# A change to a kernel

A Trainium2 kernel in raw Bass. Each change is traced through the code before it is run; then its result is given, and at the end why.

## The inputs

From the reference program:

~~~python
D_MODEL = 1024
BATCH = 1
SEQ = 512
DEPTH = 2
HEAD_DIM = 64
N_Q_HEADS = 8
N_KV_HEADS = 2
GQA_GROUP = N_Q_HEADS // N_KV_HEADS
ATTN_WIDTH = N_Q_HEADS * HEAD_DIM
KV_WIDTH = N_KV_HEADS * HEAD_DIM
N_CONV_GROUPS = 8
CONV_WIDTH = N_CONV_GROUPS * HEAD_DIM
MIX_WIDTH = ATTN_WIDTH + CONV_WIDTH
CONV_K = 3
WINDOW = 128
BLOCK = 128
D_FF = 2816
NORM_EPS = 1e-6
Q_END = ATTN_WIDTH
K_END = Q_END + KV_WIDTH
V_END = K_END + KV_WIDTH
CB_END = V_END + CONV_WIDTH
CC_END = CB_END + CONV_WIDTH
CH_END = CC_END + CONV_WIDTH
IN_WIDTH = CH_END
DEPTH_2 = 1
CONV_CH = D_MODEL // 2
CONV_WIDTH_2 = 31
MLA_HEADS = 8
QK_NOPE = D_MODEL // 16
QK_ROPE = D_MODEL // 32
V_DIM = D_MODEL // 16
Q_LORA = 3 * D_MODEL // 8
KV_LORA = D_MODEL // 4
N_BRANCH = 2
IN_COLS = 2 * CONV_CH + Q_LORA + KV_LORA + QK_ROPE + N_BRANCH * D_MODEL
MEM_LEN = 256
X_HEADS = 4
X_HEAD_DIM = D_MODEL // 8
D_FF_2 = 4 * D_MODEL
Q_BLOCK = 128
ROPE_THETA = 10000.0
EPS = 1e-6
_drawn_inputs = setup_inputs
def setup_inputs(seed=0):
    out = dict(first_inputs(seed))
    for name, value in second_inputs(seed + 1).items():
        if name != "x":
            out[name + "_2"] = value
    return out
def setup_inputs(seed=0):
    import zlib
    import numpy as np
    out = dict(_drawn_inputs(seed))
    spreads = {}
    factors = {'attn_sink': 4.452,
     'norm_mix_g_2': 6.8,
     'conv_b_2': 4.358,
     'conv_ln_g_2': 7.323,
     'conv_ln_b_2': 8.0,
     'q_norm_g_2': 8.0,
     'kv_norm_g_2': 8.0,
     'norm_xattn_g_2': 8.0,
     'norm_mem_g_2': 8.0,
     'norm_mlp_g_2': 10.12,
     'final_norm_g_2': 8.003}
    for name, (base, spread) in spreads.items():
        noise = np.random.default_rng([zlib.crc32(name.encode()), seed]).standard_normal(out[name].shape)
        drawn = base * np.exp(spread * noise) if base else spread * noise
        out[name] = __import__('jax').numpy.asarray(drawn.astype(out[name].dtype))
    for name, factor in factors.items():
        out[name] = (out[name] * factor).astype(out[name].dtype)
    return out
~~~

## The kernel

This version passes the check below. Parts that the changes do not touch are left out, as marked.

~~~python
from collections import namedtuple
from contextlib import ExitStack
import concourse.bass as bass
from concourse import mybir
P = 128
ALU = mybir.AluOpType
ACT = mybir.ActivationFunctionType
AX = mybir.AxisListType
F32 = mybir.dt.float32
F32R = mybir.dt.float32r
ds = bass.ds
RING = 4
AHEAD = 3
UNIT = 8 * P
LANDED = 64
MASKED = 1e30
def build(nc, t, out):
    S, D = t["x"].shape[1:]
    L, _, FF = t["ffn1_wg"].shape
    KC = D // P
# ... lines 21 to 27 left out
    CC = CW // P
# ... lines 29 to 37 left out
    QC, KVC = QL // P, KVL // P
# ... lines 39 to 45 left out
    FP = FF2 // P // 2
# ... lines 47 to 54 left out
    QT = S // 2
# ... lines 56 to 77 left out
    NETS = [net_of(nf) for nf in range(2 * L)]
    MPLAIN, MHT = 8, HT + 2
    MGROUPS = [(0, 6), (6, 12), (12, 18), (18, 24), (24, 2 * FP)]
    MFAST = (2 * FP - MPLAIN) // 2
# ... lines 82 to 84 left out
    MSIDES = {(w, i): MUNITS[2 * w + 1 + i] for w in range(-1, MFAST) for i in range(2) if w >= 0 or i}
    ctx = ExitStack()
    with ctx:
        def sem(name):
            return ctx.enter_context(nc.semaphore(name))
        LINE, ROW = 64, 512
# ... lines 91 to 94 left out
        def sb(name, cols, dt=F32, off=None, rows=P):
            if off is None:
                off = -(-at[0] // LINE) * LINE
                at[0] = off + cols * 4
            return nc.alloc_sbuf_tensor_at(name, [rows, cols], dt, offset=off)
        ident = sb("ident", P)
        ones = sb("ones", P)
        mask = sb("mask", P)
        st = sb("st", 4 * 8)
        st2 = sb("st2", 32)
        fin = sb("fin", 2 * TB)
# ... lines 106 to 113 stand in the diff
        P2_AT = at[0]
        inv = sb("inv", S)
        acc = sb("acc", S)
        sqt = sb("sqt", S)
        var = sb("var", S)
        inv6 = sb("inv6", S)
        tw = sb("tw", 4 * S, off=acc.manual_sbuf_range[0])
        acch = sb("acch", S, F32R, off=inv6.manual_sbuf_range[0])
# ... lines 122 to 124 left out
        identr = sb("identr", P, F32R)
# ... lines 126 to 128 left out
        cvec = sb("cvec", 3 * CC)
# ... lines 130 to 133 left out
        first_inv = sb("first_inv", S)
# ... lines 135 to 140 left out
        hid12l = sb("hid12l", S, F32R, off=first_inv.manual_sbuf_range[0])
        rows2 = dist[:, 0:P]
        rows3 = dist[:, P:2 * P]
        tmp = [sb(f"tmp{i}", S) for i in range(4)]
        hid13h = sb("hid13h", S, F32R, off=tmp[0].manual_sbuf_range[0])
        hid13l = sb("hid13l", S, F32R, off=tmp[2].manual_sbuf_range[0])
        aligned(ROW)
        region = at[0]
# ... lines 149 to 165 stand in the diff
        sq0 = sb("sq0", KC * S, off=top - KC * S * 4)
        at[0] = region
        yhi = sb("yhi", KC * S, F32R)
        ylo = sb("ylo", KC * S, F32R)
# ... lines 170 to 237 left out
        bank = [ctx.enter_context(nc.psum_tensor(f"bank{i}", [P, 512], F32)) for i in range(3)]
        psS = ctx.enter_context(nc.psum_tensor("psS", [P, 1024], F32))
        psT = ctx.enter_context(nc.psum_tensor("psT", [P, 1024], F32))
# ... lines 241 to 261 left out
        s_used = sem("weights_used")
# ... lines 263 to 281 left out
        s_gs = sem("gate_scaled")
# ... lines 283 to 386 left out
        m_r = sem("mlp_relu_done")
# ... lines 388 to 404 left out
        k_pe = sem("fast_product_done")
        k_sn = sem("fast_partial_copied")
        k_ev = sem("fast_quarter_evicted")
        s_out = [sem(f"out_written{i}") for i in range(2)]
        FFN_UNITS = [net.last_at + KC for net in NETS]
        ADDS = (len(NETS[0].groups) - 1) * KC
# ... lines 411 to 426 left out
        C_XO = C_X3 + len(ORDER3)
        C_MLP = C_XO + KC // 2
        WINDOWS_AT = MPLAIN + 1
        MLAST_AT = WINDOWS_AT + 4 * MFAST
        assert (C_MLP + WINDOWS_AT) % RING == 0
        SIDE_SLOTS = (2, 3)
        FIRST_G, FIRST_ADD = sum(net.fast for net in NETS), 2 * L * ADDS
# ... lines 434 to 467 left out
        def chunk(buf, c, lo=0, n=S):
            return buf[:, c * S + lo:c * S + lo + n]
# ... lines 470 to 491 left out
        def _(sp):
# ... lines 493 to 503 left out
            def ffn(c0, q0, l, nf, wg, wu, wd):
                net = NETS[nf]
                PLAIN, FAST, GROUPS, SIDES, LAST_AT = net.plain, net.fast, net.groups, net.sides, net.last_at
                def down_rows(u, grp, m):
                    load(c0 + u, q0, cols(wd, l, GROUPS[grp][0], GROUPS[grp][1], m * P))
                def side_rows(w, i):
# ... lines 510 to 516 left out
                    for grp, m in chunks:
                        ks = [k for g_, m_, k in unit if m_ == m]
                        k0 = GROUPS[grp][0] + ks[0]
# ... lines 520 to 641 left out
            def mlp_side_rows(w, i):
# ... lines 643 to 648 left out
                for j, (grp, m) in enumerate(chunks):
                    ks = [k for g_, m_, k in MSIDES[w, i] if (g_, m_) == (grp, m)]
                    k0 = MGROUPS[grp][0] + ks[0]
# ... lines 652 to 678 left out
        def _(pe):
            def unit(c, q, dest, tiles, rhs_hi, rhs_lo, start=True, stop=True, ready=None):
                pe.wait_ge(s_split, q + (c + 1 + RING))
                for k in range(tiles):
                    if ready is not None:
                        ready(k)
                    a, b_ = wcols(whi, c, k), wcols(wlo, c, k)
# ... lines 686 to 754 left out
            def ffn(c0, q0, N, nf, sum_at):
                fb = nf * FC
                net = NETS[nf]
                PLAIN, FAST, GROUPS, SIDES, LAST_AT, G0 = net.plain, net.fast, net.groups, net.sides, net.last_at, net.first_g
                tiles_in = net.tiles_in
                def pair(q, f, first):
                    for p in range(2):
# ... lines 762 to 766 left out
                        else:
                            if not first and p == 0:
                                pe.wait_ge(s_gs, f - 1)
# ... lines 770 to 775 left out
                            unit_by_terms(c + 1, q, b(up_b[p][:, :]), N, False)
                        else:
                            unit(c + 1, q, b(up_b[p][:, :]), KC, *xk())
                        if first and p == 0 and sum_at == 1:
# ... lines 780 to 797 stand in the diff
                            if grp or m >= 2:
                                pe.wait_ge(k_xa, nf * ADDS + grp * KC + m - 1)
                            elif m == 0:
                                pe.wait_ge(s_gs, fb + 2 * PLAIN)
# ... lines 802 to 804 left out
                        at_h, last = (GROUPS[grp][0] + k) % HT, k == tiles_in(grp) - 1
                        pe.matmul(dest, whi[:, a:a + P], chunk(hhi, at_h), start=k == 0, stop=False)
                        pe.matmul(dest, whi[:, a:a + P], chunk(hlo, at_h), start=False, stop=False)
                        mm = pe.matmul(dest, wlo[:, a:a + P], chunk(hhi, at_h), start=False, stop=last)
# ... lines 809 to 844 stand in the diff
                    n, f0 = tiles_in(-1), GROUPS[-1][0]
                    for k in range(k0, k1):
                        pe.matmul(down_b[m % 2], wcols(whi, c0 + LAST_AT + m, k), chunk(hhi, (f0 + k) % HT), start=k == 0, stop=False)
                        pe.matmul(down_b[m % 2], wcols(whi, c0 + LAST_AT + m, k), chunk(hlo, (f0 + k) % HT), start=False, stop=False)
                        mm = pe.matmul(down_b[m % 2], wcols(wlo, c0 + LAST_AT + m, k), chunk(hhi, (f0 + k) % HT), start=False, stop=k == n - 1)
                    if k1 == n:
                        mm.then_inc(s_used, 1)
                for w in range(PLAIN):
                    pair(q0 + 4 * w, fb + 2 * w, w == 0)
# ... lines 854 to 860 stand in the diff
                        pe.wait_ge(s_split, q0 + (c0 + LAST_AT + m + 1 + RING))
                        last_down(m, k0, k1)
                for m in range(2, KC):
                    pe.wait_ge(s_x, (N + 1) * KC + m - 1)
                    pe.wait_ge(s_split, q0 + (c0 + LAST_AT + m + 1 + RING))
                    last_down(m, 0, n)
            def scores(l, s):
                blk, g = s // 2, s % 2
                n = P if blk == 0 else 2 * P
                k0 = max(blk - 1, 0) * P
# ... lines 871 to 904 left out
            def mix(l, q, N):
                c = FFN_UNITS[2 * l]
                ev = l * (6 + 3 * CC)
                for i, dest in ((0, bank[0]), (1, bank[1])):
                    for k0 in (0, 4):
                        ready = None
                        if i == 0:
                            ready = lambda k, k0=k0: pe.wait_ge(s_xl, N * KC + (k0 + k + 1))
# ... lines 913 to 944 left out
                for k0, k1 in ((0, KC - 1), (KC - 1, KC)):
                    for m in range(2):
                        pe.wait_ge(s_split, q + (c + m + 1 + RING))
                        for k in range(k0, k1):
                            if m == 0 and k >= 4:
                                pe.wait_ge(c_yl, l * CC + k - 3)
                            wh, wl = wcols(whi, c + m, k), wcols(wlo, c + m, k)
# ... lines 952 to 997 left out
            def project(h, part):
                c = unit_of("head", h)
                dest, k0, n, l0 = (bank_of[("hq", h)], 0, QC, 0) if part == "q" else (bank_of[("hk", h)], QC, KVC, QC)
                for k in range(n):
                    wh, wl = wcols(whi, c, k0 + k), wcols(wlo, c, k0 + k)
# ... lines 1003 to 1089 left out
            for i in range(TB):
                if i == TB - 1:
                    pe.wait_ge(s_i2, evicted("g", 0))
                for k in range(KVC):
                    lh, ll = chunk(lath, QC + k, i * P, P), chunk(latl, QC + k, i * P, P)
                    wh, wl = whi[:, a + k * S:a + (k + 1) * S], wlo[:, a + k * S:a + (k + 1) * S]
# ... lines 1096 to 1147 left out
            for m in range(KC):
# ... lines 1149 to 1156 left out
                for j, dest, rh, rl in ((0, mc_b[m % 2], chi, clo), (1, mg_b[m % 2], a2h, a2l)):
                    if m == 0 and j == 1:
                        pe.wait_ge(a_ol, ATT1 + MLA_STEPS)
                    for k in range(4):
                        wh, wl = wcols(whi, c, 4 * j + k), wcols(wlo, c, 4 * j + k)
# ... lines 1162 to 1235 left out
            def cross_out(m, heads):
                c, i = C_XO + m // 2, m % 2
                pe.wait_ge(s_split, c + 1 + RING)
                for k in heads:
                    pe.wait_ge(d_ol, k + 1)
                    wh, wl = wcols(whi, c, 4 * i + k), wcols(wlo, c, 4 * i + k)
# ... lines 1242 to 1291 left out
            for m in range(5, KC):
                cross_out(m, range(H3))
            mlp_b = [bank[0][:, :], bank[1][:, :], bank[2][:, :], down_b[1]]
# ... lines 1295 to 1312 stand in the diff
                    if k == 0 and r >= 3:
                        pe.wait_ge(k_xa, FIRST_ADD + r - 2)
                    elif k == 0 and r == 2:
                        pe.wait_ge(m_r, MPLAIN)
# ... lines 1317 to 1319 left out
                    hh, hl = hidden(MGROUPS[grp][0] + k)
                    pe.matmul(dest, whi[:, a:a + P], hh, start=k == 0, stop=False)
                    pe.matmul(dest, whi[:, a:a + P], hl, start=False, stop=False)
                    mm = pe.matmul(dest, wlo[:, a:a + P], hh, start=False, stop=k == mlp_tiles(grp) - 1)
# ... lines 1324 to 1359 stand in the diff
                c, (f0, f1) = C_MLP + MLAST_AT + m, MGROUPS[-1]
                for k in range(k0, k1):
                    hh, hl = hidden(f0 + k)
                    pe.matmul(down_b[m % 2], wcols(whi, c, k), hh, start=k == 0, stop=False)
                    pe.matmul(down_b[m % 2], wcols(whi, c, k), hl, start=False, stop=False)
                    mm = pe.matmul(down_b[m % 2], wcols(wlo, c, k), hh, start=False, stop=k == f1 - f0 - 1)
                if k1 == f1 - f0:
                    mm.then_inc(s_used, 1)
            for f in range(MPLAIN):
                if f == 0:
                    two_units_by_terms(C_MLP, mlp_b, FINAL1 + 2, mlp_sum)
                elif f >= 2:
                    if f >= 4:
                        pe.wait_ge(m_r, f - 3)
                    unit(C_MLP + f, 0, mlp_b[f % 4], KC, *xk())
            pe.wait_ge(s_split, C_MLP + MPLAIN + 1 + RING)
            mlp_side(-1, 1).then_inc(s_used, 1)
# ... lines 1377 to 1383 stand in the diff
                for m in range(2):
                    pe.wait_ge(s_split, C_MLP + MLAST_AT + m + 1 + RING)
                    mlp_last(m, k0, k1)
            for m in range(2, KC):
                pe.wait_ge(s_x, (FINAL1 + 3) * KC + m - 1)
                pe.wait_ge(s_split, C_MLP + MLAST_AT + m + 1 + RING)
# ... lines 1390 to 1412 left out
        def _(act):
            def split(c, q, tiles=8):
# ... lines 1415 to 1418 left out
                act.activation(whi[:, a:a + n], raw[:, a:a + n], ACT.Copy).then_inc(s_hi, 1)
# ... lines 1420 to 1429 left out
            def ffn(c0, q0, N, nf):
                fb = nf * FC
                net = NETS[nf]
                PLAIN, FAST, LAST_AT, G0 = net.plain, net.fast, net.last_at, net.first_g
                side_cols, side_ends, UNIT_TILES = net.side_cols, net.side_ends, net.unit_tiles
                QUARTERS_AT, EARLY = net.quarters_at, net.early
                def landing(c):
                    act.wait_ge(landed[slot(c)], q0 * (LANDED // RING) + LANDED * (c // RING + 1))
                def corner_hi(j):
                    c, g = c0 + 4 * (PLAIN + j), G0 + j
                    landing(c)
                    if g:
                        act.wait_ge(k_pe, 5 * g - 3)
                    act.activation(cwh[:, :], raw[:, 0:UNIT], ACT.Copy).then_inc(k_h, 1)
                def sums_hi(j, i):
                    c, g = c0 + 4 * (PLAIN + j), G0 + j
                    if i:
                        act.wait_ge(s_split, q0 + c + 1 + RING)
                    else:
                        act.wait_ge(k_t, 2 * g + 2)
                    act.wait_ge(s_used, q0 + c - RING + 1 + 2 * i)
                    act.activation(whi[:, 2 * i * UNIT:(2 * i + 1) * UNIT], tw[:, i * UNIT:(i + 1) * UNIT], ACT.Copy).then_inc(s_hi, 1)
                def whole_hi(j, i):
                    c = c0 + 4 * (PLAIN + j)
                    landing(c + 2 + i)
                    act.wait_ge(s_used, q0 + c - RING + 2 + 2 * i)
                    a, b_, n = (2 * i + 1) * UNIT, (2 + i) * UNIT, side_cols(j, i)
                    act.activation(whi[:, a:a + n], raw[:, b_:b_ + n], ACT.Copy).then_inc(s_hi, 1)
                    act.activation(wlo[:, a:a + n], raw[:, b_:b_ + n], ACT.Copy, scale=-1.0).then_inc(k_nh, 1)
                def last_hi(j):
                    c, g = c0 + 4 * (PLAIN + j), G0 + j
                    landing(c + 1)
                    if g:
                        act.wait_ge(k_pe, 5 * g)
                    act.activation(dwh[:, :], raw[:, UNIT + S:2 * UNIT], ACT.Copy).then_inc(k_h, 1)
# ... lines 1465 to 1480 left out
                def quarters_hi(i):
                    act.wait_ge(k_xs, 16 * nf + 4 * i + 4)
                    act.activation(xsh[:, i * 4 * QT:(i + 1) * 4 * QT], xsum[:, :], ACT.Copy).then_inc(k_xh, 1)
                def pair(j):
                    u, f, fi = 4 * j, fb + 2 * j, 2 * j
                    for p in range(2):
# ... lines 1487 to 1496 left out
                        act.wait_ge(s_gs, f + p + 1)
# ... lines 1498 to 1509 left out
                def fast_window(w):
                    u, g, f = 4 * (PLAIN + w), G0 + w, fb + 2 * PLAIN + w
                    on = w + 1 < FAST
                    if w:
# ... lines 1514 to 1521 stand in the diff
                    if on:
# ... lines 1523 to 1540 stand in the diff
                        ahead(u + 6)
                    act.wait_ge(s_gs, f + 1)
                    act.activation(tmp[1][:, :], tmp[1][:, :], ACT.Silu).then_inc(s_si, 1)
                    if on:
# ... lines 1545 to 1559 left out
            def mix(l, q, N):
# ... lines 1561 to 1570 left out
                for i in range(5):
# ... lines 1572 to 1574 left out
                    if i == 2:
                        act.wait_ge(s_vt, l + 1)
                        act.activation(vhi[:, :], psT[:, 0:S], ACT.Copy).then_inc(s_vh, 1)
# ... lines 1578 to 1590 left out
                for u in range(3 * CC + 1):
# ... lines 1592 to 1598 left out
                    if 0 <= u - 2 < STEPS1:
# ... lines 1600 to 1602 left out
                        act.activation(pthi[:, 0:n], psT[:, 0:n], ACT.Copy).then_inc(a_th, 1)
# ... lines 1604 to 1928 left out
            def mlp_corner_hi(j):
                c, g = C_MLP + WINDOWS_AT + 4 * j, FIRST_G + j
                mlp_landing(c)
                act.wait_ge(k_pe, 5 * g - 3)
                act.activation(cwh[:, :], raw[:, 0:UNIT], ACT.Copy).then_inc(k_h, 1)
            def mlp_sums_hi(j, i):
# ... lines 1935 to 1940 left out
                act.activation(whi[:, 2 * i * UNIT:(2 * i + 1) * UNIT], tw[:, i * UNIT:(i + 1) * UNIT], ACT.Copy).then_inc(s_hi, 1)
            def mlp_whole_hi(j, i):
# ... lines 1943 to 1945 left out
                a, b_, n = (2 * i + 1) * UNIT, (2 + i) * UNIT, len(MSIDES[j, i]) * P
                act.activation(whi[:, a:a + n], raw[:, b_:b_ + n], ACT.Copy).then_inc(s_hi, 1)
                act.activation(wlo[:, a:a + n], raw[:, b_:b_ + n], ACT.Copy, scale=-1.0).then_inc(k_nh, 1)
            def mlp_last_hi(j):
                c, g = C_MLP + WINDOWS_AT + 4 * j, FIRST_G + j
                mlp_landing(c + 1)
                act.wait_ge(k_pe, 5 * g)
                act.activation(dwh[:, :], raw[:, UNIT + S:2 * UNIT], ACT.Copy).then_inc(k_h, 1)
            def mlp_ahead(u):
                if u == MPLAIN:
                    split(C_MLP + u, 0, len(MSIDES[-1, 1]))
                elif u < MLAST_AT + KC:
                    split(C_MLP + u, 0)
# ... lines 1959 to 1965 left out
            def mlp_quarters_hi(i):
                act.wait_ge(k_xs, 16 * (2 * L) + 4 * i + 4)
                act.activation(xsh[:, i * 4 * QT:(i + 1) * 4 * QT], xsum[:, :], ACT.Copy).then_inc(k_xh, 1)
            def mlp_square(f, src, dest):
                act.wait_ge(m_r, f + 1)
# ... lines 1971 to 1973 left out
            def mlp_window(w):
                g, f = FIRST_G + w, MPLAIN + 2 * w
                on = w + 1 < MFAST
# ... lines 1977 to 2001 stand in the diff
                mlp_square(f + 1, tmp[3], tmp[3])
            for f in range(MPLAIN - 2):
                mlp_ahead(f + AHEAD)
# ... lines 2005 to 2033 left out
        def _(dve):
# ... lines 2035 to 2060 left out
            def ffn(c0, q0, N, nf):
                fb = nf * FC
                net = NETS[nf]
                PLAIN, FAST, LAST_AT, G0 = net.plain, net.fast, net.last_at, net.first_g
# ... lines 2065 to 2067 left out
                def landing(c):
                    dve.wait_ge(landed[slot(c)], q0 * (LANDED // RING) + LANDED * (c // RING + 1))
# ... lines 2070 to 2115 left out
                def quarters_lo(i):
                    dve.wait_ge(k_xh, 4 * nf + i + 1)
                    rows = slice(i * 4 * QT, (i + 1) * 4 * QT)
                    dve.tensor_tensor(xsl[:, rows], xsum[:, :], xsh[:, rows].bitcast(F32), ALU.subtract).then_inc(k_xl, 1)
                def pair(j):
                    u, f, fi = 4 * j, fb + 2 * j, 2 * j
                    c = q0 + c0 + u
                    for p in range(2):
# ... lines 2124 to 2131 left out
                        dve.tensor_tensor(tmp[p][:, :], b(gate_b[p][:, :]), inv[:, :], ALU.mult).then_inc(s_gs, 1)
# ... lines 2133 to 2142 left out
                        dve.tensor_tensor(tmp[2 + p][:, :], b(up_b[p][:, :]), inv[:, :], ALU.mult).then_inc(s_us, 1)
# ... lines 2144 to 2149 left out
                def side_adds(w, i):
                    ends = side_ends(w, i)
                    if ends:
                        dve.wait_ge(s_used, q0 + c0 + 4 * (PLAIN + w) + 2 + 2 * i)
# ... lines 2154 to 2161 left out
                def fast_window(w):
                    u, g, f = 4 * (PLAIN + w), G0 + w, fb + 2 * PLAIN + w
                    c = q0 + c0 + u
                    on = w + 1 < FAST
                    t1, t2 = quarter
# ... lines 2167 to 2174 stand in the diff
                        sums_lo(w + 1, 0)
# ... lines 2176 to 2198 stand in the diff
                    dve.tensor_tensor(tmp[3][:, :], tmp[3][:, :], tmp[1][:, :], ALU.mult).then_inc(s_h, 1)
                    if on:
                        last_lo(w + 1)
                    hidden_lo(w)
                for w in range(PLAIN):
                    pair(w)
                for w in range(FAST):
                    fast_window(w)
                side_adds(FAST - 1, 1)
                for m in range(KC):
                    ahead(LAST_AT + m + AHEAD)
                    dve.wait_ge(s_used, q0 + c0 + LAST_AT + m + 1)
# ... lines 2211 to 2227 left out
            def mix(l, q, N):
# ... lines 2229 to 2240 left out
                dve.tensor_tensor(tmp[0][:, :], bank[0][:, :], inv[:, :], ALU.mult).then_inc(s_vs, 1)
                c += 2
                for i in range(5):
# ... lines 2244 to 2249 left out
                    dve.scalar_tensor_tensor(tmp[1 + i % 2][:, :], bank[(1 + i) % 3][:, :], HD ** -0.5 if i else 1.0,
                                             inv[:, :], ALU.mult, ALU.mult).then_inc(s_qs, 1)
                    if i == 2:
                        dve.wait_ge(s_vh, l + 1)
                        dve.tensor_tensor(vlo[:, :], psT[:, 0:S], vhi[:, :].bitcast(F32), ALU.subtract).then_inc(s_vl, 1)
# ... lines 2255 to 2260 left out
                def conv_part(u, c):
# ... lines 2262 to 2267 left out
                    dve.tensor_tensor(dest[:, :], bank[u % 3][:, :], inv[:, :], ALU.mult).then_inc(c_ev, 1)
# ... lines 2269 to 2616 left out
            for m in range(KC):
                split(C_MRG + m + AHEAD, 0)
                dve.wait_ge(s_used, C_MRG + m + 1)
                t1, t2 = tmp[m % 2][:, :], tmp[2 + m % 2][:, :]
# ... lines 2621 to 2764 left out
            def mlp_corner_lo(j):
                dve.wait_ge(k_h, 2 * (FIRST_G + j) + 1)
# ... lines 2767 to 2778 left out
            def mlp_sums_lo(j, i):
                dve.wait_ge(s_hi, C_MLP + WINDOWS_AT + 4 * j + 1 + 2 * i)
# ... lines 2781 to 2783 left out
            def mlp_last_lo(j):
                dve.wait_ge(k_h, 2 * (FIRST_G + j) + 2)
                dve.tensor_tensor(dwl[:, :], raw[:, UNIT + S:2 * UNIT], dwh[:, :].bitcast(F32), ALU.subtract).then_inc(s_split, 2)
            def mlp_ahead(u):
                if u == MPLAIN:
                    split(C_MLP + u, 0, len(MSIDES[-1, 1]))
                elif u < MLAST_AT + KC:
                    split(C_MLP + u, 0, 8, 2 if u == MLAST_AT else 1)
# ... lines 2792 to 2803 left out
            def mlp_quarters_lo(i):
                dve.wait_ge(k_xh, 4 * (2 * L) + i + 1)
                rows = slice(i * 4 * QT, (i + 1) * 4 * QT)
                dve.tensor_tensor(xsl[:, rows], xsum[:, :], xsh[:, rows].bitcast(F32), ALU.subtract).then_inc(k_xl, 1)
            def mlp_side_adds(w, i):
                ends = mlp_side_ends(w, i)
                if ends:
                    dve.wait_ge(s_used, C_MLP + WINDOWS_AT + 4 * w + 2 + 2 * i)
# ... lines 2812 to 2816 left out
                dve.tensor_tensor(hl, full[:, :], hh.bitcast(F32), ALU.subtract).then_inc(m_lo, 1)
            def mlp_window(w):
                c, g, f = C_MLP + WINDOWS_AT + 4 * w, FIRST_G + w, MPLAIN + 2 * w
                on = w + 1 < MFAST
# ... lines 2821 to 2829 stand in the diff
                    mlp_sums_lo(w + 1, 0)
# ... lines 2831 to 2852 stand in the diff
                mlp_hidden_lo(f, tmp[1])
                mlp_hidden_lo(f + 1, tmp[3])
            def mlp_relu(f):
                dve.wait_ge(s_used, C_MLP + f + 1)
                dve.scalar_tensor_tensor(tmp[f % 2][:, :], mlp_b[f % 4], 0.0, inv[:, :], ALU.max, ALU.mult).then_inc(m_r, 1)
# ... lines 2858 to 2879 left out
            for m in range(KC):
                mlp_ahead(MLAST_AT + m + AHEAD)
                dve.wait_ge(s_used, C_MLP + MLAST_AT + m + 1)
# ... lines 2883 to 2905 left out
        def _(pool):
# ... lines 2907 to 2997 left out
            def sides_lo(first, cols):
                for w in range(len(cols)):
                    for i in range(2):
                        a, b_, n = (2 * i + 1) * UNIT, (2 + i) * UNIT, cols[w][i]
# ... lines 3002 to 3087 left out
~~~

## The check

Each version is built for the chip and then run in the instruction-level simulator with its race detector on. The run must end, and the outputs must be finite and agree with the reference within bounds. A version can fail by a data race, a semaphore race, a deadlock, NaN or inf, wrong values, a read of memory that it has not written, or a refusal by the build. The simulator fills memory that was never written with NaN and refuses most reads of bytes that still belong to an earlier tile.

## Change 1, to the kernel above

~~~diff
--- before.py
+++ after.py
@@ -106,8 +106,8 @@
         aligned(4 * S)
         x = sb("x", KC * S)
         X_AT = at[0]
-        xhi = sb("xhi", KC * S, F32R)
-        xlo = sb("xlo", KC * S, F32R)
+        xhl = sb("xhl", 2 * KC * S, F32R)
+        xhi, xlo = xhl[:, 0:KC * S], xhl[:, KC * S:2 * KC * S]
         raw = sb("raw", RING * UNIT)
         whi = sb("whi", RING * UNIT, F32R)
         wlo = sb("wlo", RING * UNIT, F32R)
@@ -149,17 +149,22 @@
         hhi = sb("hhi", HT * S, F32R)
         at[0] += ROW // 2
         hlo = sb("hlo", HT * S, F32R)
-        xsh = sb("xsh", 4 * 4 * QT, F32R)
-        xsl = sb("xsl", 4 * 4 * QT, F32R)
+        xshl = sb("xshl", 2 * 4 * 4 * QT, F32R)
+        xsh, xsl = xshl[:, 0:4 * 4 * QT], xshl[:, 4 * 4 * QT:2 * 4 * 4 * QT]
         xg2 = sb("xg2", 2 * S, off=hhi.manual_sbuf_range[0] + (HT - 2) * S * 4)
         cwh = sb("cwh", 2 * S, F32R)
         xsum = sb("xsum", 4 * QT, off=hlo.manual_sbuf_range[0] + (HT - 2) * S * 4)
         cwl = sb("cwl", 2 * S, F32R)
         dwh = sb("dwh", S, F32R)
         dwl = sb("dwl", S, F32R)
-        part = [sb(f"part{i}", QT) for i in range(3)]
+        part = [sb(f"part{i}", S) for i in range(2)]
         assert at[0] <= nc.sbuf_usable_end, (at[0], nc.sbuf_usable_end)
         top = at[0]
+        paired = lambda a, lo: a[:, :].rearrange("p (h n) -> p h n", h=2)[:, :, lo:lo + QT]
+        folds = lambda a: a.rearrange("p (h n) -> p h n", h=2)
+        part.append(sb("part2", S, off=first_inv.manual_sbuf_range[0]))
+        assert cvec.manual_sbuf_range[0] >= identr.manual_sbuf_range[0] + 4 * S
+        mlp_part = part[:2] + [sb("mlp_part2", S, off=identr.manual_sbuf_range[0])]
         at[0] = region
         xin = sb("xin", TB * D)
         rows1 = sb("rows1", P)
@@ -780,18 +785,17 @@
                             if nf:
                                 norm_sum(N)
                             pe.wait_ge(s_x, N * KC + 3)
-                def terms(dest, wh, wl, at_w, moving, start, stop, resumed=False):
+                def terms(dest, wh, wl, at_w, moving, start, stop):
                     for k in range(4):
                         a, b_ = wh[:, at_w + k * P:at_w + (k + 1) * P], wl[:, at_w + k * P:at_w + (k + 1) * P]
-                        mh, ml = moving(k)
-                        pe.matmul(dest, a, mh, start=start and k == 0, stop=False, skip_group_check=resumed)
-                        pe.matmul(dest, a, ml, start=False, stop=False, skip_group_check=resumed)
-                        mm = pe.matmul(dest, b_, mh, start=False, stop=stop and k == 3, skip_group_check=resumed)
+                        mhl, mh = moving(k)
+                        pe.matmul(folds(dest), a, mhl, start=start and k == 0, stop=False, skip_group_check=True)
+                        mm = pe.matmul(dest[:, 0:QT], b_, mh, start=False, stop=stop and k == 3, skip_group_check=True)
                     return mm
                 def corner(k0, t0):
-                    return lambda k: (chunk(xhi, k0 + k, t0, QT), chunk(xlo, k0 + k, t0, QT))
+                    return lambda k: (paired(xhl, (k0 + k) * S + t0), chunk(xhi, k0 + k, t0, QT))
                 def summed(j):
-                    return lambda k: (xsh[:, (4 * k + j) * QT:(4 * k + j + 1) * QT], xsl[:, (4 * k + j) * QT:(4 * k + j + 1) * QT])
+                    return lambda k: (paired(xshl, (4 * k + j) * QT), xsh[:, (4 * k + j) * QT:(4 * k + j + 1) * QT])
                 def side(w, i):
                     for j, (grp, m, k) in enumerate(SIDES[w][i]):
                         if k == 0:
@@ -809,36 +813,36 @@
                     return mm
                 def fast_window(w):
                     c, q, g = c0 + 4 * (PLAIN + w), q0, G0 + w
-                    bank_a, bank_c, bank_d = bank[0][:, 0:QT], bank[1][:, 0:QT], psT[:, 0:QT]
+                    bank_a, bank_c, bank_d = bank[0][:, :], bank[1][:, :], psT[:, 0:S]
                     pe.wait_ge(k_lo, 3 * g + 1)
                     if w:
-                        pe.wait_ge(k_ev, 4 * g - 1)
+                        pe.wait_ge(k_ev, 7 * g - 2)
                     else:
                         pe.wait_ge(s_gs, fb + 2 * PLAIN - 1)
                     terms(bank_a, cwh, cwl, 0, corner(0, 0), True, True).then_inc(k_pe, 1)
                     if w:
-                        pe.wait_ge(k_ev, 4 * g - 3)
+                        pe.wait_ge(k_ev, 7 * g - 6)
                     terms(bank_d, cwh, cwl, S, corner(4, 0), True, True).then_inc(k_pe, 1)
                     pe.wait_ge(k_lo, 3 * g + 2)
-                    pe.wait_ge(k_sn, 3 * g + 1)
+                    pe.wait_ge(k_sn, 4 * g + 1)
                     if w == 0:
                         pe.wait_ge(k_xl, 4 * nf + 4)
-                    terms(bank_a, whi, wlo, 0, summed(1), False, True, True).then_inc(k_pe, 1)
+                    terms(bank_a, whi, wlo, 0, summed(1), False, True).then_inc(k_pe, 1)
                     if w:
-                        pe.wait_ge(k_ev, 4 * g)
+                        pe.wait_ge(k_ev, 7 * g - 1)
                     else:
                         pe.wait_ge(s_us, fb + 2 * PLAIN - 1)
                     terms(bank_c, whi, wlo, S, summed(0), True, True).then_inc(s_used, 1)
                     pe.wait_ge(k_lo, 3 * g + 3)
-                    pe.wait_ge(k_sn, 3 * g + 2)
-                    terms(bank_a, whi, wlo, 2 * UNIT, summed(2), False, True, True).then_inc(k_pe, 1)
+                    pe.wait_ge(k_sn, 4 * g + 2)
+                    terms(bank_a, whi, wlo, 2 * UNIT, summed(2), False, True).then_inc(k_pe, 1)
                     pe.wait_ge(k_sl[0], 16 * (g + 1))
                     side(w, 0).then_inc(s_used, 1)
-                    pe.wait_ge(k_sn, 3 * g + 3)
-                    terms(bank_a, whi, wlo, 2 * UNIT + S, corner(4, QT), False, True, True).then_inc(s_used, 1)
+                    pe.wait_ge(k_sn, 4 * g + 3)
+                    terms(bank_a, whi, wlo, 2 * UNIT + S, corner(4, QT), False, True).then_inc(s_used, 1)
                     pe.wait_ge(s_split, q + c + 3 + RING)
-                    pe.wait_ge(k_ev, 4 * g + 2)
-                    terms(bank_c, dwh, dwl, 0, summed(3), False, True, True).then_inc(k_pe, 1)
+                    pe.wait_ge(k_ev, 7 * g + 3)
+                    terms(bank_c, dwh, dwl, 0, summed(3), False, True).then_inc(k_pe, 1)
                     pe.wait_ge(k_sl[1], 16 * (g + 1))
                     side(w, 1).then_inc(s_used, 1)
                 def last_down(m, k0, k1):
@@ -854,7 +858,7 @@
                 for w in range(FAST):
                     fast_window(w)
                 n = tiles_in(-1)
-                pe.wait_ge(k_ev, 4 * (G0 + FAST) - 3)
+                pe.wait_ge(k_ev, 7 * (G0 + FAST) - 6)
                 for k0, k1 in ((0, n - 1), (n - 1, n)):
                     pe.wait_ge(s_hl, fb + FC - n + k1)
                     for m in range(2):
@@ -1295,18 +1299,17 @@
             def mlp_sum():
                 pe.wait_ge(s_sq, (FINAL1 + 3) * KC)
                 pe.matmul(psO[:, :], ones[:, :], acc[:, :], start=True, stop=True).then_inc(s_ss, 1)
-            def mlp_terms(dest, wh, wl, at_w, moving, start, stop, resumed=False):
+            def mlp_terms(dest, wh, wl, at_w, moving, start, stop):
                 for k in range(4):
                     a, b_ = wh[:, at_w + k * P:at_w + (k + 1) * P], wl[:, at_w + k * P:at_w + (k + 1) * P]
-                    mh, ml = moving(k)
-                    pe.matmul(dest, a, mh, start=start and k == 0, stop=False, skip_group_check=resumed)
-                    pe.matmul(dest, a, ml, start=False, stop=False, skip_group_check=resumed)
-                    mm = pe.matmul(dest, b_, mh, start=False, stop=stop and k == 3, skip_group_check=resumed)
+                    mhl, mh = moving(k)
+                    pe.matmul(folds(dest), a, mhl, start=start and k == 0, stop=False, skip_group_check=True)
+                    mm = pe.matmul(dest[:, 0:QT], b_, mh, start=False, stop=stop and k == 3, skip_group_check=True)
                 return mm
             def mlp_corner(k0, t0):
-                return lambda k: (chunk(xhi, k0 + k, t0, QT), chunk(xlo, k0 + k, t0, QT))
+                return lambda k: (paired(xhl, (k0 + k) * S + t0), chunk(xhi, k0 + k, t0, QT))
             def mlp_summed(j):
-                return lambda k: (xsh[:, (4 * k + j) * QT:(4 * k + j + 1) * QT], xsl[:, (4 * k + j) * QT:(4 * k + j + 1) * QT])
+                return lambda k: (paired(xshl, (4 * k + j) * QT), xsh[:, (4 * k + j) * QT:(4 * k + j + 1) * QT])
             def mlp_side(w, i):
                 for j, (grp, m, k) in enumerate(MSIDES[w, i]):
                     r = grp * KC + m
@@ -1324,36 +1327,36 @@
                 return mm
             def mlp_window(w):
                 c, g = C_MLP + WINDOWS_AT + 4 * w, FIRST_G + w
-                bank_a, bank_c, bank_d = bank[0][:, 0:QT], bank[1][:, 0:QT], psT[:, 0:QT]
+                bank_a, bank_c, bank_d = bank[0][:, :], bank[1][:, :], psT[:, 0:S]
                 pe.wait_ge(k_lo, 3 * g + 1)
                 if w:
-                    pe.wait_ge(k_ev, 4 * g - 1)
+                    pe.wait_ge(k_ev, 7 * g - 2)
                 else:
                     pe.wait_ge(m_r, 5)
                 mlp_terms(bank_a, cwh, cwl, 0, mlp_corner(0, 0), True, True).then_inc(k_pe, 1)
                 if w:
-                    pe.wait_ge(k_ev, 4 * g - 3)
+                    pe.wait_ge(k_ev, 7 * g - 6)
                 mlp_terms(bank_d, cwh, cwl, S, mlp_corner(4, 0), True, True).then_inc(k_pe, 1)
                 pe.wait_ge(k_lo, 3 * g + 2)
-                pe.wait_ge(k_sn, 3 * g + 1)
+                pe.wait_ge(k_sn, 4 * g + 1)
                 if w == 0:
                     pe.wait_ge(k_xl, 8 * L + 4)
-                mlp_terms(bank_a, whi, wlo, 0, mlp_summed(1), False, True, True).then_inc(k_pe, 1)
+                mlp_terms(bank_a, whi, wlo, 0, mlp_summed(1), False, True).then_inc(k_pe, 1)
                 if w:
-                    pe.wait_ge(k_ev, 4 * g)
+                    pe.wait_ge(k_ev, 7 * g - 1)
                 else:
                     pe.wait_ge(m_r, 6)
                 mlp_terms(bank_c, whi, wlo, S, mlp_summed(0), True, True).then_inc(s_used, 1)
                 pe.wait_ge(k_lo, 3 * g + 3)
-                pe.wait_ge(k_sn, 3 * g + 2)
-                mlp_terms(bank_a, whi, wlo, 2 * UNIT, mlp_summed(2), False, True, True).then_inc(k_pe, 1)
+                pe.wait_ge(k_sn, 4 * g + 2)
+                mlp_terms(bank_a, whi, wlo, 2 * UNIT, mlp_summed(2), False, True).then_inc(k_pe, 1)
                 pe.wait_ge(k_sl[0], 16 * (g + 1))
                 mlp_side(w, 0).then_inc(s_used, 1)
-                pe.wait_ge(k_sn, 3 * g + 3)
-                mlp_terms(bank_a, whi, wlo, 2 * UNIT + S, mlp_corner(4, QT), False, True, True).then_inc(s_used, 1)
+                pe.wait_ge(k_sn, 4 * g + 3)
+                mlp_terms(bank_a, whi, wlo, 2 * UNIT + S, mlp_corner(4, QT), False, True).then_inc(s_used, 1)
                 pe.wait_ge(s_split, c + 3 + RING)
-                pe.wait_ge(k_ev, 4 * g + 2)
-                mlp_terms(bank_c, dwh, dwl, 0, mlp_summed(3), False, True, True).then_inc(k_pe, 1)
+                pe.wait_ge(k_ev, 7 * g + 3)
+                mlp_terms(bank_c, dwh, dwl, 0, mlp_summed(3), False, True).then_inc(k_pe, 1)
                 pe.wait_ge(k_sl[1], 16 * (g + 1))
                 mlp_side(w, 1).then_inc(s_used, 1)
             def mlp_last(m, k0, k1):
@@ -1377,7 +1380,7 @@
             for w in range(MFAST):
                 mlp_window(w)
             n = mlp_tiles(-1)
-            pe.wait_ge(k_ev, 4 * (FIRST_G + MFAST) - 3)
+            pe.wait_ge(k_ev, 7 * (FIRST_G + MFAST) - 6)
             pe.wait_ge(k_xa, FIRST_ADD + (len(MGROUPS) - 1) * KC - 2)
             for k0, k1 in ((0, n - 1), (n - 1, n)):
                 pe.wait_ge(m_lo, MGROUPS[-1][0] + k1)
@@ -1514,8 +1517,8 @@
                         whole_hi(w, 1)
                     act.wait_ge(k_pe, 5 * g + 1)
                     if g:
-                        act.wait_ge(k_ev, 4 * g - 3)
-                    act.activation(part[0][:, :], bank[0][:, 0:QT], ACT.Copy).then_inc(k_sn, 1)
+                        act.wait_ge(k_ev, 7 * g - 5)
+                    act.activation(part[0][:, :], bank[0][:, :], ACT.Copy).then_inc(k_sn, 1)
                     if w == 0:
                         hidden_hi(-1)
                         whole_hi(0, 1)
@@ -1523,18 +1526,21 @@
                         corner_hi(w + 1)
                     act.wait_ge(k_pe, 5 * g + 3)
                     if g:
-                        act.wait_ge(k_ev, 4 * g)
-                    act.activation(part[2][:, :], bank[0][:, 0:QT], ACT.Copy).then_inc(k_sn, 1)
+                        act.wait_ge(k_ev, 7 * g)
+                    act.activation(part[2][:, :], bank[0][:, :], ACT.Copy).then_inc(k_sn, 1)
                     act.wait_ge(k_pe, 5 * g + 4)
                     if g:
-                        act.wait_ge(k_ev, 4 * g - 2)
-                    act.activation(part[1][:, :], bank[0][:, 0:QT], ACT.Copy).then_inc(k_sn, 1)
+                        act.wait_ge(k_ev, 7 * g - 2)
+                    act.activation(part[1][:, :], bank[0][:, :], ACT.Copy).then_inc(k_sn, 1)
                     if on:
                         sums_hi(w + 1, 0)
                         whole_hi(w + 1, 0)
                     else:
                         ahead(u + 4)
                         ahead(u + 5)
+                    act.wait_ge(s_used, q0 + c0 + u + 3)
+                    act.wait_ge(k_ev, 7 * g + 4)
+                    act.activation(part[1][:, 0:QT], bank[0][:, QT:S], ACT.Copy).then_inc(k_sn, 1)
                     if on:
                         sums_hi(w + 1, 1)
                     else:
@@ -1977,25 +1983,31 @@
                 if w:
                     mlp_whole_hi(w, 1)
                 act.wait_ge(k_pe, 5 * g + 1)
-                act.wait_ge(k_ev, 4 * g - 3)
-                act.activation(part[0][:, :], bank[0][:, 0:QT], ACT.Copy).then_inc(k_sn, 1)
+                act.wait_ge(k_ev, 7 * g - 5)
+                act.activation(part[0][:, :], bank[0][:, :], ACT.Copy).then_inc(k_sn, 1)
                 if w == 0:
                     mlp_whole_hi(0, 1)
                 if on:
                     mlp_corner_hi(w + 1)
                 act.wait_ge(k_pe, 5 * g + 3)
-                act.wait_ge(k_ev, 4 * g)
-                act.activation(part[2][:, :], bank[0][:, 0:QT], ACT.Copy).then_inc(k_sn, 1)
+                act.wait_ge(k_ev, 7 * g + 0)
+                act.activation(mlp_part[2][:, :], bank[0][:, :], ACT.Copy).then_inc(k_sn, 1)
                 act.wait_ge(k_pe, 5 * g + 4)
-                act.wait_ge(k_ev, 4 * g - 2)
-                act.activation(part[1][:, :], bank[0][:, 0:QT], ACT.Copy).then_inc(k_sn, 1)
+                act.wait_ge(k_ev, 7 * g - 2)
+                act.activation(part[1][:, :], bank[0][:, :], ACT.Copy).then_inc(k_sn, 1)
                 if on:
                     mlp_sums_hi(w + 1, 0)
                     mlp_whole_hi(w + 1, 0)
+                else:
+                    for j in range(AHEAD - 1):
+                        mlp_ahead(MLAST_AT + j)
+                act.wait_ge(s_used, C_MLP + WINDOWS_AT + 4 * w + 3)
+                act.wait_ge(k_ev, 7 * g + 4)
+                act.activation(part[1][:, 0:QT], bank[0][:, QT:S], ACT.Copy).then_inc(k_sn, 1)
+                if on:
                     mlp_sums_hi(w + 1, 1)
                 else:
-                    for j in range(AHEAD):
-                        mlp_ahead(MLAST_AT + j)
+                    mlp_ahead(MLAST_AT + AHEAD - 1)
                 mlp_square(f, tmp[1], tmp[1])
                 if on:
                     mlp_last_hi(w + 1)
@@ -2167,8 +2179,10 @@
                     if w:
                         side_adds(w - 1, 1)
                     dve.wait_ge(k_pe, 5 * g + 2)
-                    dve.wait_ge(k_sn, 3 * g + 1)
-                    dve.tensor_tensor(tmp[1][:, t1], psT[:, 0:QT], part[0][:, :], ALU.add).then_inc(k_ev, 1)
+                    dve.wait_ge(k_sn, 4 * g + 1)
+                    dve.tensor_tensor(part[0][:, :], psT[:, 0:S], part[0][:, :], ALU.add).then_inc(k_ev, 1)
+                    dve.wait_ge(k_ev, 7 * g + 1)
+                    dve.tensor_tensor(tmp[1][:, t1], part[0][:, t1], part[0][:, t2], ALU.add).then_inc(k_ev, 1)
                     if on:
                         corner_lo(w + 1)
                         weight_sums(w + 1)
@@ -2176,23 +2190,28 @@
                     else:
                         ahead(u + 4)
                     dve.wait_ge(k_pe, 5 * g + 4)
-                    dve.wait_ge(k_sn, 3 * g + 3)
+                    dve.wait_ge(k_sn, 4 * g + 3)
+                    dve.tensor_tensor(part[1][:, :], bank[1][:, :], part[1][:, :], ALU.add).then_inc(k_ev, 1)
                     dve.wait_ge(s_hl, f)
-                    dve.tensor_tensor(tmp[3][:, t2], bank[1][:, 0:QT], part[1][:, :], ALU.add).then_inc(k_ev, 1)
+                    dve.wait_ge(k_ev, 7 * g + 3)
+                    dve.tensor_tensor(tmp[3][:, t2], part[1][:, t1], part[1][:, t2], ALU.add).then_inc(k_ev, 1)
                     side_adds(w, 0)
                     if not on:
                         ahead(u + 5)
                     dve.wait_ge(s_used, c + 3)
-                    dve.tensor_tensor(tmp[1][:, t2], bank[0][:, 0:QT], inv[:, t2], ALU.mult).then_inc(k_ev, 1)
-                    dve.wait_ge(k_ev, 4 * g + 1)
-                    dve.tensor_tensor(tmp[1][:, t1], tmp[1][:, t1], inv[:, t1], ALU.mult).then_inc(s_gs, 1)
+                    dve.wait_ge(k_sn, 4 * g + 4)
+                    dve.tensor_tensor(tmp[1][:, t2], bank[0][:, 0:QT], part[1][:, t1], ALU.add).then_inc(k_ev, 1)
+                    dve.wait_ge(k_ev, 7 * g + 5)
+                    dve.tensor_tensor(tmp[1][:, :], tmp[1][:, :], inv[:, :], ALU.mult).then_inc(s_gs, 1)
                     if on:
                         sums_lo(w + 1, 1)
                     else:
                         ahead(u + 6)
                     dve.wait_ge(k_pe, 5 * g + 5)
-                    dve.tensor_tensor(tmp[3][:, t1], bank[1][:, 0:QT], part[2][:, :], ALU.add).then_inc(k_ev, 1)
-                    dve.wait_ge(k_ev, 4 * g + 4)
+                    dve.tensor_tensor(part[2][:, :], bank[1][:, :], part[2][:, :], ALU.add).then_inc(k_ev, 1)
+                    dve.wait_ge(k_ev, 7 * g + 6)
+                    dve.tensor_tensor(tmp[3][:, t1], part[2][:, t1], part[2][:, t2], ALU.add).then_inc(k_ev, 1)
+                    dve.wait_ge(k_ev, 7 * g + 7)
                     dve.tensor_tensor(tmp[3][:, :], tmp[3][:, :], inv[:, :], ALU.mult).then_inc(s_us, 1)
                     dve.wait_ge(s_us, f + 1)
                     dve.wait_ge(s_si, f + 1)
@@ -2821,9 +2840,11 @@
                 t1, t2 = halves
                 mlp_side_adds(w - 1, 1)
                 dve.wait_ge(k_pe, 5 * g + 2)
-                dve.wait_ge(k_sn, 3 * g + 1)
+                dve.wait_ge(k_sn, 4 * g + 1)
+                dve.tensor_tensor(part[0][:, :], psT[:, 0:S], part[0][:, :], ALU.add).then_inc(k_ev, 1)
                 dve.wait_ge(m_lo, f)
-                dve.tensor_tensor(tmp[1][:, t1], psT[:, 0:QT], part[0][:, :], ALU.add).then_inc(k_ev, 1)
+                dve.wait_ge(k_ev, 7 * g + 1)
+                dve.tensor_tensor(tmp[1][:, t1], part[0][:, t1], part[0][:, t2], ALU.add).then_inc(k_ev, 1)
                 if on:
                     mlp_corner_lo(w + 1)
                     mlp_weight_sums(w + 1)
@@ -2831,22 +2852,27 @@
                 else:
                     mlp_ahead(MLAST_AT)
                 dve.wait_ge(k_pe, 5 * g + 4)
-                dve.wait_ge(k_sn, 3 * g + 3)
-                dve.tensor_tensor(tmp[3][:, t2], bank[1][:, 0:QT], part[1][:, :], ALU.add).then_inc(k_ev, 1)
+                dve.wait_ge(k_sn, 4 * g + 3)
+                dve.tensor_tensor(part[1][:, :], bank[1][:, :], part[1][:, :], ALU.add).then_inc(k_ev, 1)
+                dve.wait_ge(k_ev, 7 * g + 3)
+                dve.tensor_tensor(tmp[3][:, t2], part[1][:, t1], part[1][:, t2], ALU.add).then_inc(k_ev, 1)
                 mlp_side_adds(w, 0)
                 if not on:
                     mlp_ahead(MLAST_AT + 1)
                 dve.wait_ge(s_used, c + 3)
-                dve.scalar_tensor_tensor(tmp[1][:, t2], bank[0][:, 0:QT], 0.0, inv[:, t2], ALU.max, ALU.mult).then_inc(k_ev, 1)
-                dve.wait_ge(k_ev, 4 * g + 1)
-                dve.scalar_tensor_tensor(tmp[1][:, t1], tmp[1][:, t1], 0.0, inv[:, t1], ALU.max, ALU.mult).then_inc(m_r, 1)
+                dve.wait_ge(k_sn, 4 * g + 4)
+                dve.tensor_tensor(tmp[1][:, t2], bank[0][:, 0:QT], part[1][:, t1], ALU.add).then_inc(k_ev, 1)
+                dve.wait_ge(k_ev, 7 * g + 5)
+                dve.scalar_tensor_tensor(tmp[1][:, :], tmp[1][:, :], 0.0, inv[:, :], ALU.max, ALU.mult).then_inc(m_r, 1)
                 if on:
                     mlp_sums_lo(w + 1, 1)
                 else:
                     mlp_ahead(MLAST_AT + 2)
                 dve.wait_ge(k_pe, 5 * g + 5)
-                dve.tensor_tensor(tmp[3][:, t1], bank[1][:, 0:QT], part[2][:, :], ALU.add).then_inc(k_ev, 1)
-                dve.wait_ge(k_ev, 4 * g + 4)
+                dve.tensor_tensor(mlp_part[2][:, :], bank[1][:, :], mlp_part[2][:, :], ALU.add).then_inc(k_ev, 1)
+                dve.wait_ge(k_ev, 7 * g + 6)
+                dve.tensor_tensor(tmp[3][:, t1], mlp_part[2][:, t1], mlp_part[2][:, t2], ALU.add).then_inc(k_ev, 1)
+                dve.wait_ge(k_ev, 7 * g + 7)
                 dve.scalar_tensor_tensor(tmp[3][:, :], tmp[3][:, :], 0.0, inv[:, :], ALU.max, ALU.mult).then_inc(m_r, 1)
                 if on:
                     mlp_last_lo(w + 1)
~~~

### Trace

1. The hunks, in order (S=512, KC=8, QT=256).
- xhi and xlo become the halves of one tensor `xhl` (8192 elements).
- xsh and xsl become the halves of `xshl` (8192 elements).
- `part` becomes two S-wide tiles plus `part2` on first_inv's bytes. `mlp_part2` lies on identr's bytes. `paired`, `folds` and one assert are new.
- PE `terms`: two matmuls per k, a 512-column one and a 256-column one.
- PE `fast_window`: whole bank[0], bank[1] and psT[:, 0:S]; k_ev counts 7 per window, k_sn 4.
- PE wait after the loop: `7 * (G0 + FAST) - 6`.
- The same three hunks for the MLP.
- ACT (FFN, MLP): full-bank copies and a fourth copy, `part[1][:, 0:QT]` from `bank[0][:, QT:S]`.
- DVE (FFN, MLP): seven k_ev increments that fold the two halves.

2. Numbering of increments in window g.
- k_ev: E1 part0+=psT (7g+1), E2 tmp1[t1] (7g+2), E3 part1+=bank1 (7g+3), E4 tmp3[t2] (7g+4), E5 tmp1[t2] (7g+5), E6 part2+=bank1 (7g+6), E7 tmp3[t1] (7g+7).
- k_sn: S1 part0, S2 part2, S3 part1, S4 half of part1 (4g+1 to 4g+4).
- Each semaphore has one incrementing engine. The counts are the same in FFN and MLP, so g runs on unbroken into FIRST_G.

3. Operands. `paired(xhl, lo)` is [128, 2, 256] with a middle step of 4096 elements. The largest lo is 7·512+256=3840, ending at 4096+4096=8192, the row's end. For xshl the largest lo is 15·256=3840, with the same end. The step stays inside the partition's row and fits 16 bits. `folds(dest)` is 512 fp32 columns, exactly one bank, and the moving size is 512. Every new DVE add has at most one PSUM input, and its SBUF inputs start at partition 0. On a 3-D float32r moving operand the Trainium skill does not say.

4. Accumulation. Does the narrow matmul add or overwrite? The Trainium skill, "PSUM — Partial Sum Buffer", states that a first matmul clears the bank's written-bits and sets those of the columns it writes. The `start` matmul writes all 512 columns, so `dest[:, 0:QT]` adds afterwards. Resumed groups pass start=False and engine reads leave the bits alone. Columns 0:256 hold wh·mh+wl·mh and columns 256:512 hold wh·ml. Their sum is the old three-term product.

5. Values. E1 and E2 fold psT+part0 into tmp1[t1]. This path uses `corner(0, 0)` and `corner(4, 0)`, tokens 0:256, so t1 is the slice 0:QT; its definition is left out. E5 adds `bank[0][:, 0:QT]` to `part[1][:, t1]`, which S4 filled from the upper half, so the slices match. The inv scaling now covers the whole of tmp1 once, after `wait_ge(k_ev, 7 * g + 5)`, which covers E2 and E5. In the MLP, the max with 0 comes after the fold. The arithmetic is unchanged.

6. PE against bank readers.
- bank_a restart waits 7g−2: g=1 gives 5, E5 of window 0; g=5 gives 33=28+5. E5 waited `k_sn, 4 * g + 4`, so S4's read of bank[0] is also done.
- bank_d waits 7g−6: g=1 gives 1, E1, the window's only read of psT[:, 0:S].
- bank_c restart waits 7g−1: g=1 gives 6, E6, the last bank[1] read.
- bank_c resume waits 7g+3, E3.
- The bank_a resumes wait 4g+1, 4g+2 and 4g+3, the copies S1, S2, S3.
- After the loop, 7(G0+FAST)−6 = 7(last g)+1, E1 of the last window.
- At w=0, `s_gs`, `s_us` and `m_r` 5 and 6 follow reads of whole banks, so the wider columns are covered.

Every bank write has its reader behind it.

7. Does S4 collide with another engine on bank[0]? It waits `s_used, q0 + c0 + u + 3`. PE's s_used increments in a window are bank_c (+1), side 0 (+2), the last bank_a term (+3) and side 1 (+4), so the write is complete. DVE's E5 read of the same bank stands behind `dve.wait_ge(k_sn, 4 * g + 4)`, so the two readers never overlap.

8. ACT writes against DVE reads of the parts.
- S1 waits 7g−5 (g=1: 2, E2, the last read of part0).
- S2 waits 7g (g=1: 7, E7, the last read of part2).
- S3 waits 7g−2 (E5, the last read of part1).
- S4 waits 7g+4 (g=0: 4, E4), after E3's write and E4's read.

In the other direction, E1 waits 4g+1, E3 waits 4g+3, and E6 follows the wait 4g+4, which includes S2. Same-engine read-after-write is waited at 7g+1, +3, +5, +6 and +7. The `s_hl` and `m_lo` waits move past E3 and E1 respectively, which write only parts, and still precede the tmp writes. These orders hold.

9. Can the new ACT waits close a cycle?
- s_used +3 needs S3, which ACT issues earlier. The old next step, `sums_hi(w + 1, 1)`, already waited c+4−RING+1+2 = c+3.
- E4 needs DVE to pass `sums_lo(w + 1, 0)`, fed by `sums_hi(w + 1, 0)` ahead of S4. It also needs `s_hl ≥ f`; for w=0 that comes from `hidden_hi(-1)` just after S1, and for w>0 the producing lines are left out.
- Last window: DVE's ahead(u+4) and ahead(u+5) precede E5, and ACT issues both before S4; ahead(u+6) follows on both engines.
- MLP last window (w=11, MFAST=12): `range(AHEAD - 1)` gives units MLAST_AT and MLAST_AT+1 before S4, and MLAST_AT+2 after, mirrored on DVE.

No cycle appears.

10. New names on old bytes. part2 is written whole by S2 before E6 reads it, and mlp_part2 likewise. hid12l shares first_inv's bytes, and the MLP uses `mlp_part[2]` in S2, E6 and E7, so it never writes there. S2 follows `k_pe, 5 * g + 3`, which PE reaches after the plain pairs. The readers of first_inv, identr and the buffers between identr and cvec are left out. So are the sizes that decide the new assert.

11. Space. The parts in the region grow from 3072 to 4096 bytes, and the merged tensors keep their sizes. `top` and sq0 shift by 1024 bytes. The total cannot be formed, since several allocations are left out. Any other waits on k_ev or k_sn, and any use of xhi or xsh as a handle, would also be in omitted lines.

12. Weighing. The printed lines show every k_ev and k_sn count remapped to the right event, legal bank sizes, correct accumulation and no wait cycle. The riskiest new access is S4, which reads bank[0] and overwrites part1 in mid-window. It is closed by `act.wait_ge(k_ev, 7 * g + 4)`, the s_used wait and `dve.wait_ge(k_sn, 4 * g + 4)`. The remaining doubt lies in the aliases on first_inv and identr, the 1024 extra bytes and the 3-D float32r operand, none of which the printed lines show failing. The version is expected to pass.

Verdict before the run: it passes the check (chance of passing: 70 in 100).

### Result

The version passed the check. It also gave the right result on a Trainium2 chip.

## Why change 1 passed

A near version read memory that it had not written, or went out of bounds:

~~~text
RuntimeError: Attempt to read data for sbuf tensor xhl_106 (id: 63) accessed memory that's potentially conflicting with
  - xhi_56 (line 99, 
~~~

From that version to this one:

~~~diff
--- before.py
+++ after.py
@@ -107,6 +107,6 @@
         x = sb("x", KC * S)
         X_AT = at[0]
-        xhi = sb("xhi", KC * S, F32R)
-        xlo = sb("xlo", KC * S, F32R)
+        xhl = sb("xhl", 2 * KC * S, F32R)
+        xhi, xlo = xhl[:, 0:KC * S], xhl[:, KC * S:2 * KC * S]
         raw = sb("raw", RING * UNIT)
         whi = sb("whi", RING * UNIT, F32R)
@@ -150,6 +150,6 @@
         at[0] += ROW // 2
         hlo = sb("hlo", HT * S, F32R)
-        xsh = sb("xsh", 4 * 4 * QT, F32R)
-        xsl = sb("xsl", 4 * 4 * QT, F32R)
+        xshl = sb("xshl", 2 * 4 * 4 * QT, F32R)
+        xsh, xsl = xshl[:, 0:4 * 4 * QT], xshl[:, 4 * 4 * QT:2 * 4 * 4 * QT]
         xg2 = sb("xg2", 2 * S, off=hhi.manual_sbuf_range[0] + (HT - 2) * S * 4)
         cwh = sb("cwh", 2 * S, F32R)
@@ -161,8 +161,4 @@
         assert at[0] <= nc.sbuf_usable_end, (at[0], nc.sbuf_usable_end)
         top = at[0]
-        assert xlo.manual_sbuf_range[0] == xhi.manual_sbuf_range[0] + 4 * KC * S
-        assert xsl.manual_sbuf_range[0] == xsh.manual_sbuf_range[0] + 16 * KC * QT // 2
-        xhl = sb("xhl", 2 * KC * S, F32R, off=xhi.manual_sbuf_range[0])
-        xshl = sb("xshl", 2 * 16 * QT, F32R, off=xsh.manual_sbuf_range[0])
         paired = lambda a, lo: a[:, :].rearrange("p (h n) -> p h n", h=2)[:, :, lo:lo + QT]
         folds = lambda a: a.rearrange("p (h n) -> p h n", h=2)
~~~

The new matmul in `terms` reads the high and low halves in one access, `paired(xhl, (k0 + k) * S + t0)`, and `summed` does the same through `paired(xshl, ...)`. The weak place is the name under which those bytes were written. In the near version `xhi` and `xlo` were tensors of their own, and `xhl` was laid over them with `off=xhi.manual_sbuf_range[0]`. The writers still wrote `xhi` and `xlo`, and nothing wrote `xhl`. The message names the pair: a read of `xhl_106` conflicting with `xhi_56`. The reader is likely PE's first `corner(0, 0)` term.

The rule comes from the check and the message: the simulator refuses most reads of bytes that still belong to another tensor. The line `xhi, xlo = xhl[:, 0:KC * S], xhl[:, KC * S:2 * KC * S]` makes every write land in `xhl`, and the `xsh, xsl` line does the same for `xshl`; a refusal on `xshl` was not run. The aliases `part2` and `mlp_part2` remain, but the ACT copies write them whole under their own names before DVE adds into them. The near version's asserts put the alias on the same bytes, so harm on a chip is unlikely (not run).

The trace in hindsight. Steps 6 to 9 decided it by remapping each `k_ev` and `k_sn` count; step 10 tested who writes `part2` and `mlp_part2`. The same question was never put to `xhl`, where the near version failed, or to `xshl`: step 1 notes the merge and step 3 checks the operands' bounds, not their writers. Step 9 gives "MFAST=12" and "w=11" without working: `FP = FF2 // P // 2` is 16 for `D_FF_2` = 4096, so `MFAST = (2 * FP - MPLAIN) // 2` is (32−8)//2 = 12, which confirms both; Steps 5, 9, 10 and 11 rested on left-out lines. The passes settle the 1024 extra bytes, the new assert, the aliases and the 3-D float32r operand.

To carry over. When a change reads two SBUF tensors through one wider access pattern, check that the wide tensor is the one allocated and written, with the old names as slices of it. Most reads through a second tensor laid over bytes written under other names are refused until those bytes are written under its own name.
